# A change to a kernel

A Trainium2 kernel in raw Bass. Each change is traced through the code before it is run; then its result is given, and at the end why.

## The inputs

From the reference program:

~~~python
D_MODEL = 1024
BATCH = 1
SEQ = 256
DEPTH = 2
DEC_BATCH = 8
DEC_SEQ = 8
PAST_LEN = 256
PAGE_SIZE = 128
N_MIXERS = 2
N_ATTN_LAYERS = (DEPTH + 1) // 2
N_RET_LAYERS = DEPTH // 2
ATTN_HEADS = 16
ATTN_HEAD_DIM = 64
ATTN_WIDTH = ATTN_HEADS * ATTN_HEAD_DIM
IDX_HEADS = 8
IDX_DIM = 64
IDX_TOPK_MAX = 256
Q_BLOCK = 128
ROPE_THETA = 10000.0
ATTN_IN = 3 * ATTN_WIDTH + IDX_HEADS * IDX_DIM + IDX_DIM + IDX_HEADS
RET_HEADS = 4
RET_QK_DIM = D_MODEL // RET_HEADS
RET_V_DIM = 2 * D_MODEL // RET_HEADS
RET_CHUNK = 128
RET_IN = 2 * RET_HEADS * RET_QK_DIM + 2 * RET_HEADS * RET_V_DIM
N_EXPERTS = 16
N_GROUPS = 4
EXPERTS_PER_GROUP = N_EXPERTS // N_GROUPS
TOPK_EXPERTS = 2
EXPERT_DIM = D_MODEL // 2
DEEPNORM_ALPHA = (2 * DEPTH) ** 0.25
DEEPNORM_BETA = (8 * DEPTH) ** -0.25
LN_EPS = 1e-5
kernel_name = "hybrid_dsa_retention_moe_step"
F32 = jnp.float32
_drawn_inputs = setup_inputs
def setup_inputs(seed: int = 0) -> dict:
    key = jax.random.key(seed)
    ks = jax.random.split(key, 24)
    n_pages = PAST_LEN // PAGE_SIZE
    used = DEC_BATCH * n_pages
    pool = used + used // 4
    def nrm(k, shape, scale):
        return jax.random.normal(k, shape, F32) * scale
    return {
        'x_prompt': nrm(ks[0], (BATCH, SEQ, D_MODEL), 1.0),
        'x_sample': nrm(ks[1], (DEC_BATCH, DEC_SEQ, D_MODEL), 1.0),
        'cache_k': nrm(ks[2], (N_ATTN_LAYERS, pool, PAGE_SIZE, ATTN_HEADS, ATTN_HEAD_DIM), 1.0),
        'cache_v': nrm(ks[3], (N_ATTN_LAYERS, pool, PAGE_SIZE, ATTN_HEADS, ATTN_HEAD_DIM), 1.0),
        'cache_idx_k': nrm(ks[4], (N_ATTN_LAYERS, pool, PAGE_SIZE, IDX_DIM), 1.0),
        'state_ret': nrm(ks[5], (N_RET_LAYERS, DEC_BATCH, RET_HEADS, RET_QK_DIM, RET_V_DIM), 0.3),
        'page_table': jax.random.permutation(ks[6], pool)[:used].reshape(DEC_BATCH, n_pages).astype(jnp.int32),
        'w_in_attn': nrm(ks[7], (N_ATTN_LAYERS, D_MODEL, ATTN_IN), D_MODEL ** -0.5),
        'w_out_attn': nrm(ks[8], (N_ATTN_LAYERS, ATTN_WIDTH, D_MODEL), ATTN_WIDTH ** -0.5 * DEEPNORM_BETA),
        'w_in_ret': nrm(ks[9], (N_RET_LAYERS, D_MODEL, RET_IN), D_MODEL ** -0.5),
        'ret_norm_gain': 1.0 + nrm(ks[10], (N_RET_LAYERS, RET_HEADS * RET_V_DIM), 0.02),
        'w_out_ret': nrm(ks[11], (N_RET_LAYERS, RET_HEADS * RET_V_DIM, D_MODEL), (RET_HEADS * RET_V_DIM) ** -0.5 * DEEPNORM_BETA),
        'w_router': nrm(ks[12], (D_MODEL, N_EXPERTS), D_MODEL ** -0.5),
        'b_router': nrm(ks[13], (N_EXPERTS,), 0.01),
        'w_exp_gate': nrm(ks[14], (DEPTH, N_EXPERTS, D_MODEL, EXPERT_DIM), D_MODEL ** -0.5),
        'w_exp_up': nrm(ks[15], (DEPTH, N_EXPERTS, D_MODEL, EXPERT_DIM), D_MODEL ** -0.5),
        'w_exp_down': nrm(ks[16], (DEPTH, N_EXPERTS, EXPERT_DIM, D_MODEL), EXPERT_DIM ** -0.5 * DEEPNORM_BETA),
        'ln_gain': 1.0 + nrm(ks[17], (DEPTH, 2, D_MODEL), 0.02),
        'ln_bias': nrm(ks[18], (DEPTH, 2, D_MODEL), 0.02),
    }
def setup_inputs(seed=0):
    import zlib
    import numpy as np
    out = dict(_drawn_inputs(seed))
    spreads = {}
    factors = {'ret_norm_gain': 5.353}
    for name, (base, spread) in spreads.items():
        noise = np.random.default_rng([zlib.crc32(name.encode()), seed]).standard_normal(out[name].shape)
        drawn = base * np.exp(spread * noise) if base else spread * noise
        out[name] = __import__('jax').numpy.asarray(drawn.astype(out[name].dtype))
    for name, factor in factors.items():
        out[name] = (out[name] * factor).astype(out[name].dtype)
    return out
~~~

## The kernel

This version passes the check below. Parts that the changes do not touch are left out, as marked.

~~~python
from contextlib import ExitStack
import numpy as np
import concourse.bass as bass
from concourse import mybir
ALU = mybir.AluOpType
ACT = mybir.ActivationFunctionType
AX = mybir.AxisListType.X
F32 = mybir.dt.float32
F32R = mybir.dt.float32r
I32 = mybir.dt.int32
D = 1024
KC = D // 128
# ... lines 13 to 15 left out
ROWS = [128, 128, 64]
# ... lines 17 to 22 left out
NE, NGRP, EPG, ED = 16, 4, 4, 512
SLOTS = 64
# ... lines 25 to 36 left out
def plan_slots():
    place, before, high, high_before, held = {}, {}, {}, {}, {}
    def load(key, s):
        place[key], before[key], held[s] = s, held.get(s), key
# ... lines 41 to 87 left out
def last_product(unit):
    kind, u = unit
    if kind in ("moe0", "moe1"):
        p, what = u // 6, u % 6 // 2
        return (("gate", "up", "down")[what], int(kind[3]), p) + ((1,) if what == 2 else ())
    return {"in": ("in", IN_ORDER.index(u) if kind == "in" else 0, 2), "cache": ("pv_s", u), "out": ("proj", 0, 2, u),
            "rin": ("rin", u, 2), "rout": ("proj", 1, 2, u // 2)}[kind]
def psum_uses():
    count, use = [0] * 8, {}
    def take(key, bank):
        use[key] = (bank, count[bank])
        count[bank] += 1
    def turn(name):
        for t in range(3):
            for h in range(2):
                take((name, t, h), 2 * t + h)
    def moe(L):
# ... lines 105 to 119 stand in the diff
                    take(("scatter", L, p - 1, j), (6, 7, 5)[j % 3])
            take(("gturn", L, p), 4)
            take(("down", L, p, 0), 6)
            take(("down", L, p, 1), 7)
        for j in range(6):
            take(("scatter", L, NE // 2 - 1, j), (6, 7, 5)[j % 3])
# ... lines 126 to 132 left out
    turn("x0")
# ... lines 134 to 206 left out
USE = psum_uses()
# ... lines 208 to 260 left out
def nth(key, p):
    if isinstance(p, int):
        return USE[key(p)]
# ... lines 264 to 269 stand in the diff
        out[n] = view[:, at:at + w]
        at += w
    return out
class Chain:
    def __init__(self, eng, sem):
        self.eng, self.sem, self.n = eng, sem, 0
    def __call__(self, ins):
        self.n = self.n + 1
        ins.then_inc(self.sem, 1)
        self.eng.wait_ge(self.sem, self.n)
def build(nc, A, O):
    with ExitStack() as ctx:
        def sb(name, width, dt=F32, rows=128):
            return ctx.enter_context(nc.sbuf_tensor(name, [rows, width], dt))
        def sem(name):
            return ctx.enter_context(nc.semaphore(name))
        as_parts = {}
        def sb_with_parts(name, width):
            at = -(-nc.sbuf_base // 32) * 32
            a = sb(name, width)
            assert nc.sbuf_base == at + 4 * width
            as_parts[name] = nc.alloc_sbuf_tensor_at(name + "_parts", [128, width], F32R, offset=at)
            return a
# ... lines 293 to 299 stand in the diff
        stats = sb("stats", 3 * 12 + 3 * 2 + 3 * 4)
        epst = sb("epst", 1)
        pages = sb("pages", NSEQ * 2, I32, 1)
        most = sb("most", 4, I32, 1)
        wrt = sb("wrt", KC * NE)
        bro = sb("bro", NE)
        ARENA = 22030
        narrow = nc.alloc_sbuf_tensor_at("narrow_parts", [128, KC * W_KW], F32R, offset=-(-nc.sbuf_base // 32) * 32)
        arena = sb_with_parts("arena", ARENA)
        bank = [ctx.enter_context(nc.psum_tensor(f"bank{b}", [128, 512], F32)) for b in range(8)]
        X = Xt[:, :].rearrange("p (t d) -> p t d", t=3)
        XT = XTt[:, :].rearrange("p (c t) -> p c t", c=KC)
# ... lines 312 to 320 left out
        def part(width, start=None):
            if start is not None:
                at[0] = start
            a = arena[:, at[0]:at[0] + width]
            at[0] += width
            assert at[0] <= ARENA, at[0]
            return a
# ... lines 328 to 357 left out
        PT = part(1024).rearrange("p (b n) -> p b n", b=2)
        osel = part(256)
        O2 = part(64)
# ... lines 361 to 367 stand in the diff
        rt = [ys[:, i * 3 * NE:(i + 1) * 3 * NE] for i in range(8)]
        gatev = part(3 * NE).rearrange("p (t e) -> p t e", t=3)
        place = part(3 * NE).rearrange("p (t e) -> p t e", t=3)
        chosen = part(3 * NE).rearrange("p (t e) -> p t e", t=3)
# ... lines 372 to 379 stand in the diff
        v = part(3 * RH * RV).rearrange("p (t h n) -> p t h n", t=3, h=RH)
        kt_flat = part(3 * D)
        kt = kt_flat.rearrange("p (t h d) -> p t h d", t=3, h=RH)
# ... lines 383 to 390 left out
        kd = part(D).rearrange("p (h d) -> p h d", h=RH)
# ... lines 392 to 400 left out
        bank_full = [sem(f"bank_full{b}") for b in range(8)]
        bank_free = [sem(f"bank_free{b}") for b in range(8)]
        landed = [sem(f"landed{i}") for i in range(NRING)]
        state_stored = [sem(f"state_stored{s}") for s in range(NSEQ)]
        dve_step, act_step = sem("dve_step"), sem("act_step")
        x_in, com_in, attn_c_in, ret_c_in = sem("x_in"), sem("com_in"), sem("attn_c_in"), sem("ret_c_in")
        router_in, gain_in, pages_in = sem("router_in"), sem("gain_in"), sem("pages_in")
        ln_in = [sem(f"ln_in{j}") for j in range(4)]
        ik_in = sem("ik_in")
        bro_in = sem("bro_in")
        zeroed = sem("zeroed")
        e_used, re_used = sem("e_used"), sem("re_used")
        r_ready, rk_ready = sem("r_ready"), sem("rk_ready")
        tile_stored = [sem(f"tile_stored{t}") for t in range(3)]
        v_stored, y_stored = sem("v_stored"), sem("y_stored")
        relu_used, qib_ready, bias_ready = sem("relu_used"), sem("qib_ready"), sem("bias_ready")
        qb_ready, new_kt = sem("qb_ready"), sem("new_kt")
        max_s, exp_s, p_s, o2_s = sem("max_s"), sem("exp_s"), sem("p_s"), sem("o2_s")
        max_ready, exp_ready, p_ready = sem("max_ready"), sem("exp_ready"), sem("p_ready")
        var_ready, std_ready, x_ready, y_begun = sem("var_ready"), sem("std_ready"), sem("x_ready"), sem("y_begun")
# ... lines 421 to 426 stand in the diff
        qm_ready, kd_ready, go_ready = sem("qm_ready"), sem("kd_ready"), sem("go_ready")
        high_ready, low_ready, first_low_ready, x_high = (sem("high_ready"), sem("low_ready"), sem("first_low_ready"),
                                                          sem("x_high"))
        ro_high, ro_ready, rout_used = sem("ro_high"), sem("ro_ready"), sem("rout_used")
        extra_landed = [sem("extra_landed0"), sem("extra_landed1")]
        ys_high, oht_ready = sem("ys_high"), sem("oht_ready")
        half_ready, silu_ready = sem("half_ready"), sem("silu_ready")
        NIN = len(IN_ORDER)
        block = ctx.enter_context(nc.Block())
        NPAIR = NE // 2
        def wait_full(eng, *key):
            b, n = USE[key]
            eng.wait_ge(bank_full[b], n + 1)
            return bank[b]
        def wait_emptied(eng, *key):
            b, n = USE[key]
            eng.wait_ge(bank_free[b], n + 1)
# ... lines 444 to 485 left out
        def high_part(act, d):
# ... lines 487 to 489 left out
            for k in ([slice(0, 4), slice(4, 8)] if d == 0 else [slice(0, 8)]):
                act.activation(rounded(key)[:, k], weights(key)[:, k], ACT.Copy).then_inc(high_ready, 1)
        def low_part(pool, d):
            key = PARTED[d]
            pool.wait_ge(high_ready, d + 2)
            pool.tensor_tensor(single(weights(key)), weights(key), rounded(key), ALU.subtract).then_inc(low_ready, 1)
# ... lines 496 to 506 left out
        def expert_load(sp, L, j, p, parity=0):
# ... lines 508 to 514 left out
            if isinstance(p, int):
                src = expert_weights(L, what, 2 * p + j % 2)
                sp.wait_ge(bank_full[b], USE[last_product((f"moe{L}", 6 * (p - back) + j))][1] + 1)
            else:
                sp.wait_ge(bank_full[b], k - back * dn + 1)
# ... lines 520 to 538 left out
        def overflow_loads(sp, L):
            S = over[L]
            def body(n, b, e):
                for name, buf in (("gate", 0), ("up", 1), ("down", 0)):
                    src = A["w_exp_" + name][L, bass.ds(e, 1)].rearrange("o (k p) n -> p (o k) n", p=128)
                    sp.wait_ge(S["pe"], n * OV["pe"] + (3 if name == "down" else 1))
                    sp.dma_start(wover[buf].rearrange("p (k n) -> p k n", k=4 if name == "down" else KC), src).then_inc(S[name], 16)
            wait_full(sp, "gate", L, NPAIR - 1)
# ... lines 547 to 549 left out
        def _(sp):
            sp.dma_start(pages[0:1, :], A["page_table"].rearrange("s g -> (s g)").rearrange("(o s) -> o s", o=1)).then_inc(pages_in, 16)
            for t in range(3):
                sp.dma_start(X[0:ROWS[t], t, :], token_rows(A["x_p"], A["x_s"], t)).then_inc(x_in, 16)
            for kind, u in STREAM:
# ... lines 555 to 566 left out
                if kind == "cache":
                    if u == 0:
                        sp.wait_ge(pages_in, 16)
                    for g in range(2):
                        page = sp.value_load(pages[0:1, 2 * u + g:2 * u + g + 1], min_val=0, max_val=A["cache_k"].shape[1] - 1)
                        for j, cache in enumerate((A["cache_k"], A["cache_v"])):
                            src = cache[0, bass.ds(page, 1)].rearrange("o p h d -> p (o h d)")
                            sp.dma_start(slot(where)[:, (2 * j + g) * D:(2 * j + g + 1) * D], src).then_inc(landed[where], 16)
                    continue
                sp.dma_start(weights((kind, u)), unit_source(kind, u)).then_inc(landed[where], 16)
            overflow_loads(sp, 1)
        @block.gpsimd
        def _(pool):
# ... lines 580 to 585 stand in the diff
            pool.memset(epst[:, :], EPS).then_inc(zeroed, 1)
            pool.dma_start(bro[:, :], A["b_router"].rearrange("(o e) -> o e", o=1).to_broadcast([128, NE])).then_inc(bro_in, 16)
            for L in range(2):
                pool.memset(most[0:1, 2 + L:3 + L], 0).then_inc(over[L]["pe"], 1)
            pool.wait_ge(pages_in, 16)
            for s in range(NSEQ):
                for g in range(2):
                    page = pool.value_load(pages[0:1, 2 * s + g:2 * s + g + 1], min_val=0, max_val=A["cache_k"].shape[1] - 1)
                    src = A["cache_idx_k"][0, bass.ds(page, 1)].rearrange("o p d -> p (o d)")
# ... lines 595 to 598 left out
            for t in range(3):
                pool.wait_ge(r_ready, 3 + t + 1)
                pool.dma_start(token_rows(O["ik_p"], O["ik_s"], t), R[0:ROWS[t], t, 0:ID]).then_inc(tile_stored[t], 16)
            for d in (3, 4, 5):
                low_part(pool, d)
            for n in (4, 5):
# ... lines 605 to 607 left out
                for t in range(3):
                    pool.wait_ge(r_ready, 3 * n + t + 1)
                    pool.dma_start(token_rows(O["k_p"], O["k_s"], t)[:, (n - 4) * 512:(n - 3) * 512],
                                   R[0:ROWS[t], t, :]).then_inc(tile_stored[t], 16)
            for t in range(3):
                wait_emptied(pool, "in", 7, t)
                pool.dma_start(token_rows(O["v_p"], O["v_s"], t), V[0:ROWS[t], t, :]).then_inc(v_stored, 16)
            pool.wait_ge(relu_used, IH)
            wait_full(pool, "ikturn", NSEQ - 1)
            ln_load(0)
# ... lines 618 to 623 stand in the diff
            pool.dma_start(gain, A["ret_norm_gain"][0].rearrange("(c p) -> p c", p=128), allow_slow_non_contiguous=True).then_inc(gain_in, 16)
            for n in range(1, 8):
                low_part(pool, NIN + n)
            for s in range(NSEQ):
# ... lines 628 to 636 left out
            pool.wait_ge(kd_ready, NSEQ + 1)
            ln_load(2)
            for n in range(9, 16):
# ... lines 640 to 645 stand in the diff
            for t in range(3):
                pool.wait_ge(tile_stored[t], 3 * 16)
            for b in range(2):
# ... lines 649 to 652 left out
        def wait_expert_landed(eng, L, j, p, parity, half):
            if j >= 2:
                eng.wait_ge(landed[j], p * 16 + LANDED[f"moe{L}", j])
            elif parity:
                eng.wait_ge(extra_landed[j], half * 16 + (NPAIR // 2 * L + 1) * 16)
            else:
                eng.wait_ge(landed[j], half * 16 + LANDED[f"moe{L}", j])
# ... lines 660 to 662 left out
        def experts_pe(pe, L, fill, full):
            def nfill(key, p):
                b, n = nth(key, p)
                pe.wait_ge(bank_free[b], n)
                return bank[b]
            def nemptied(key, p):
                b, n = nth(key, p)
                pe.wait_ge(bank_free[b], n + 1)
# ... lines 671 to 673 left out
            ps = fill(("counts", L))
            pe.matmul(ps[:, 0:3 * NE], C["tri"], chosen.rearrange("p t e -> p (t e)"), start=True, stop=False)
            pe.matmul(ps[:, NE:3 * NE], ones[:, :], chosen[:, 0:2, :].rearrange("p t e -> p (t e)"), start=False, stop=False)
            pe.matmul(ps[:, 2 * NE:3 * NE], ones[:, :], chosen[:, 0, :], start=False, stop=True).then_inc(full(("counts", L)), 1)
            ps = fill(("totals", L))
# ... lines 679 to 696 stand in the diff
                    pe.wait_ge(bank_free[b], n)
                    t, h = j // 2, j % 2
                    r = ROWS[t]
# ... lines 700 to 708 stand in the diff
                        wait_expert_landed(pe, L, 2 * what + j, p, parity, half)
# ... lines 710 to 729 stand in the diff
                    r = ROWS[t]
                    last = pe.transpose(ps[:, t * 128:t * 128 + r], G[0:r, t].rearrange("p j s -> p (j s)"), ident[0:r, 0:r])
                last.then_inc(full(("gturn", L, 0)), 1)
                if not first:
                    scatter(p, lambda x: x - 1, range(3, 6))
                nemptied(lambda x: ("hturn", L, x), p)
                for j in range(2):
                    wait_expert_landed(pe, L, 4 + j, p, parity, half)
                for h in range(2):
                    ps = nfill(lambda x, h=h: ("down", L, x, h), p)
                    for k in range(4):
                        for j in range(2):
# ... lines 742 to 753 stand in the diff
            scatter(NPAIR, lambda x: x - 1)
            def over_body(n, b, e):
                S = over[L]
                def wait_step(eng, k):
                    pe.wait_ge(S[eng], n * OV[eng] + k)
                wait_step("dve", 2)
# ... lines 760 to 767 stand in the diff
                    wait_step(("gate", "up")[what], 16)
                    for k in range(KC):
                        last = pe.matmul(bank[2 + what][0:64, :], xs[:, k, 0:64], wover[what].rearrange("p (k n) -> p k n", k=KC)[:, k, :],
# ... lines 771 to 773 left out
                for m in range(4):
                    last = pe.transpose(bank[4][:, m * 128:(m + 1) * 128], hid[:, m * 128:(m + 1) * 128], ident)
                last.then_inc(S["pe"], 1)
                for t in range(3):
                    r = ROWS[t]
                    last = pe.transpose(bank[5][0:64, t * 128:t * 128 + r], G[0:r, t, 0, :], ident[0:r, 0:r])
                last.then_inc(S["pe"], 1)
                wait_step("act", 3)
                wait_step("down", 16)
# ... lines 783 to 796 left out
            with pe.If(any_over):
                for b in range(8):
                    last_use = max(n for key, (bb, n) in USE.items() if bb == b and before_overflow(key, L))
                    pe.wait_ge(bank_free[b], last_use + 1)
                overflow_loop(pe, over_body)
                pe.wait_ge(over[L]["dve"], (TOK // SLOTS - 1) * NE * OV["dve"])
        @block.tensor
        def _(pe):
            def fill(key):
                b, n = USE[key]
                if n:
                    pe.wait_ge(bank_free[b], n)
                return bank[b]
            def full(key):
                return bank_full[USE[key][0]]
# ... lines 812 to 887 left out
            for n in range(8):
# ... lines 889 to 891 left out
                for t in range(3):
                    halfway = None
                    if n == 0:
                        wait_emptied(pe, "x0", t, 1)
                        wait_emptied(pe, "x0", t, 0)
# ... lines 897 to 899 left out
                    project(fill(("in", n, t)), t, x_parts, parts(key), width_of(key), halfway=halfway).then_inc(full(("in", n, t)), 1)
# ... lines 901 to 1015 left out
            for u in range(2):
                wait_landed(pe, ("out", u))
                for t in range(3):
# ... lines 1019 to 1022 left out
                    project(fill(("proj", 0, t, u)), t, lambda t, _, k: oT[:, k, t * 128:t * 128 + ROWS[t]], [weights(("out", u))]).then_inc(full(("proj", 0, t, u)), 1)
# ... lines 1024 to 1026 left out
            for n in range(8):
                pe.wait_ge(low_ready, NIN + n)
                for t in range(3):
# ... lines 1030 to 1032 left out
                    project(fill(("rin", n, t)), t, x_parts, parts(("rin", n))).then_inc(full(("rin", n, t)), 1)
# ... lines 1034 to 1102 left out
            for n in range(4):
                pe.wait_ge(low_ready, NIN + 8 + n)
                for t in range(3):
                    project(fill(("rin", 8 + n, t)), t, x_parts, parts(("rin", 8 + n))).then_inc(full(("rin", 8 + n, t)), 1)
                    if n:
                        turn_o(n - 1, t)
            for u in range(2):
                banks = [fill(("proj", 1, t, u)) for t in range(3)]
                for kh in range(2):
# ... lines 1112 to 1119 left out
                    for t in range(3):
# ... lines 1121 to 1123 left out
                        elif t == 2:
                            last.then_inc(rout_used, 1)
            turn("x3", 6, route(1))
            experts_pe(pe, 1, fill, full)
        def norm_act(act, j):
            for t in range(3):
                act.wait_ge(var_ready, 3 * j + t + 1)
                r = ROWS[t]
                act.activation(sv[0:r, t, 0:1], mv[0:r, t, 1:2], ACT.Sqrt, bias=epst[0:r, 0:1]).then_inc(std_ready, 1)
        def experts_act(act, L):
            def nth_full(key, p):
                b, n = nth(key, p)
                act.wait_ge(bank_full[b], n + 1)
                return bank[b], bank_free[b]
            act.wait_ge(logit_max, L + 1)
# ... lines 1139 to 1156 stand in the diff
                if not (isinstance(p, int) and p == 0 and L == 0):
                    act.wait_ge(oht_ready, p + NPAIR * L)
                act.activation(GT[:, :], ps[:, 0:TOK], ACT.Copy, accum_out=gs).then_inc(free, 1)
                b, n = nth(lambda x: ("gturn", L, x), p)
                act.wait_ge(bank_free[b], n + 1)
# ... lines 1162 to 1172 stand in the diff
                         (2, lambda: act.activation(sil[0:64, :], bank[2][0:64, :], ACT.Silu)),
                         (4, lambda: act.activation(hT[:, :, 0:64], bank[4][:, :].rearrange("p (m s) -> p m s", m=4)[:, :, 0:64], ACT.Copy)),
                         (5, lambda: act.activation(GT[0:64, :], bank[5][0:64, 0:TOK], ACT.Copy)),
                         (6, lambda: act.activation(ys[0:64, 0:512], bank[6][0:64, :], ACT.Copy)),
                         (7, lambda: act.activation(ys[0:64, 512:1024], bank[7][0:64, :], ACT.Copy))]
# ... lines 1178 to 1183 left out
        def _(act):
            step = Chain(act, act_step)
            def copy(out, in_):
                return act.activation(out, in_, ACT.Copy)
# ... lines 1188 to 1219 left out
            act.dma_start(arena[:, 2 * D:2 * D + sum(ATTN_C.values())], A["c_attn"]).then_inc(attn_c_in, 16)
# ... lines 1221 to 1349 left out
            def round_gated(n, t):
                wait_emptied(act, "oturn", n, t)
                cols, high = gated_places(n, t)
                copy(single(high), rlow[n][:, :, cols]).then_inc(ro_high, 1)
# ... lines 1354 to 1371 left out
        def bass_step(a, start, count, stride, width):
            part, _ = a.ap[0], a.ap[1]
            return bass.AP(a.tensor, a.offset + start, [list(part), [stride, count], [1, width]])
        def experts_dve(dve, L, step):
            def nth_full(key, p):
                b, n = nth(key, p)
                dve.wait_ge(bank_full[b], n + 1)
                return bank[b], bank_free[b]
# ... lines 1380 to 1398 left out
            dve.tensor_copy(e3[0:64, 2, :], ps[0:64, 2 * NE:3 * NE]).then_inc(freed(("router", L)), 1)
            wait_emptied(dve, "router", L)
            step(dve.tensor_reduce(one[0], e3, AX, ALU.max))
            dve.tensor_tensor(e3, e3, over16(one[0]), ALU.subtract).then_inc(logit_max, 1)
# ... lines 1403 to 1433 left out
            step(dve.tensor_scalar(chosen, sel3, TAKEN, None, ALU.is_equal))
            step(dve.tensor_tensor(gatev, e3, chosen, ALU.mult))
            dve.tensor_tensor(chosen, chosen, over16(C["valid"]), ALU.mult).then_inc(chosen_ready, 1)
            step(dve.tensor_reduce(one[1], gatev, AX, ALU.add))
            step(dve.reciprocal(one[2], one[1]))
            step(dve.tensor_tensor(gatev, gatev, over16(one[2]), ALU.mult))
            ps = wait_full(dve, "counts", L)
            dve.wait_ge(chosen_ready, L + 1)
            dve.scalar_tensor_tensor(out=place, in0=ps[:, 0:3 * NE].rearrange("p (t e) -> p t e", t=3), scalar=1.0, in1=chosen,
                                     op0=ALU.add, op1=ALU.mult).then_inc(freed(("counts", L)), 1)
# ... lines 1444 to 1463 stand in the diff
                    t, h = j // 2, j % 2
# ... lines 1465 to 1488 stand in the diff
                for h in range(2):
                    ps, free = nth_full(lambda x, h=h: ("down", L, x, h), p)
                    dve.wait_ge(ys_high, p * 2 + (2 * NPAIR * L + h + 1))
                    half = slice(h * 512, (h + 1) * 512)
# ... lines 1493 to 1510 stand in the diff
            S = over[L]
# ... lines 1512 to 1518 stand in the diff
                for t in range(3):
                    last = dve.tensor_tensor(G[:, t, 0, :], OH[:, t, 0, :], gatev[:, t, bass.ds(e, 1)].to_broadcast([128, SLOTS]), ALU.mult)
                last.then_inc(S["dve"], 1)
                dve.wait_ge(S["pe"], n * OV["pe"] + 4)
                dve.wait_ge(S["act"], n * OV["act"] + 2)
                dve.tensor_tensor(hid[0:64, :], sil[0:64, :], bank[3][0:64, :], ALU.mult).then_inc(S["dve"], 1)
                for j in range(6):
                    dve.wait_ge(S["pe"], n * OV["pe"] + 9 + j)
                    t, h = j // 2, j % 2
                    y = Y[0:ROWS[t], t, h * 512:(h + 1) * 512]
                    dve.tensor_tensor(y, y, bank[OVER_BANK[j]][0:ROWS[t], :], ALU.add).then_inc(S["dve"], 1)
            with dve.If(overflow_any(dve, L)):
                overflow_loop(dve, over_body)
                dve.wait_ge(S["dve"], (TOK // SLOTS - 1) * NE * OV["dve"])
        @block.vector
        def _(dve):
            step = Chain(dve, dve_step)
            def rope(x, y, a, table, nh, d, r, used, ready):
                cos = table[0:r, 0, :].unsqueeze(1).to_broadcast([r, 2 * nh, d // 2])
# ... lines 1538 to 1587 left out
            def low_x(name, count):
                for t in range(3):
                    for h in range(2):
# ... lines 1591 to 1595 left out
                        dve.tensor_tensor(single(low), ps[:, :].rearrange("p (c t) -> p c t", c=4)[:, :, 0:r], single(high),
                                          ALU.subtract).then_inc(freed((name, t, h)), 1)
            low_x("x0", 0)
            for i, k in enumerate((slice(0, 4), slice(4, 8))):
                dve.wait_ge(high_ready, i + 1)
                w = weights(PARTED[0])[:, k]
                dve.tensor_tensor(single(w), w, rounded(PARTED[0])[:, k], ALU.subtract).then_inc(first_low_ready, 1)
# ... lines 1603 to 1606 left out
            dve.tensor_tensor(WP[0:64], AC["wsel"][0:64].rearrange("p (s t) -> p s t", s=NSEQ),
                              ps[0:64, 0:64].unsqueeze(1).to_broadcast([64, NSEQ, 64]), ALU.mult).then_inc(freed(("wspread",)), 1)
# ... lines 1609 to 1662 left out
            def scale(n):
# ... lines 1664 to 1668 left out
                dve.tensor_tensor(view, view, small[:, c + 6:c + 8].unsqueeze(2).to_broadcast([128, 2, nk]), ALU.mult).then_inc(p_ready, 1)
            for n in range(16):
# ... lines 1671 to 1677 left out
                dve.tensor_tensor(view, ps[:, 0:2 * nk].rearrange("p (j k) -> p j k", j=2),
                                  bias_p[:, qt, 0:nk].unsqueeze(1).to_broadcast([128, 2, nk]), ALU.add).then_inc(freed(("attn", qt, cc, par)), 1)
# ... lines 1680 to 1694 left out
            for s in range(NSEQ + 2):
# ... lines 1696 to 1723 left out
                if 0 < s <= NSEQ:
                    b = s - 1
                    ps = wait_full(dve, "pv_s", b)
                    dve.tensor_tensor(osel.rearrange("p (h d) -> p h d", h=4), ps[:, 0:256].rearrange("p (h d) -> p h d", h=4),
                                      AC["hsel"].unsqueeze(2).to_broadcast([128, 4, HD]), ALU.mult).then_inc(freed(("pv_s", b)), 1)
# ... lines 1729 to 1802 left out
            dve.tensor_tensor(kp, kp, RC["kdecay"].unsqueeze(2).to_broadcast([128, 2 * RH, RQ]), ALU.mult).then_inc(kd_ready, 1)
# ... lines 1804 to 1858 left out
            def gained(n, t):
# ... lines 1860 to 1865 left out
                dve.tensor_tensor(rlow[n][:, :, cols], ps[:, :].rearrange("p (c t) -> p c t", c=4)[:, :, 0:r],
                                  gain[:, 4 * n:4 * n + 4].unsqueeze(2).to_broadcast([128, 4, r]), ALU.mult).then_inc(freed(("oturn", n, t)), 1)
            def gated_low(n, t):
                dve.wait_ge(ro_high, 3 * n + t + 1)
                cols, high = gated_places(n, t)
                dve.tensor_tensor(single(rlow[n][:, :, cols]), rlow[n][:, :, cols], single(high),
                                  ALU.subtract).then_inc(ro_ready, 1)
# ... lines 1873 to 1914 left out
~~~

## The check

Each version is built for the chip and then run in the instruction-level simulator with its race detector on. The run must end, and the outputs must be finite and agree with the reference within bounds. A version can fail by a data race, a semaphore race, a deadlock, NaN or inf, wrong values, a read of memory that it has not written, or a refusal by the build. The simulator fills memory that was never written with NaN and refuses most reads of bytes that still belong to an earlier tile.

## Change 1, to the kernel above

~~~diff
--- before.py
+++ after.py
@@ -105,15 +105,15 @@
         take(("router", L), 6)
         take(("counts", L), 7)
         take(("totals", L), 4)
-        def gather(p):
-            take(("gather", L, p, 0), 0)
-            take(("gather", L, p, 1), 1)
+        def gather(g):
+            for q in range(4):
+                take(("gather", L, g, q), q % 2)
         gather(0)
         for p in range(NE // 2):
             take(("gate", L, p), 2)
             take(("up", L, p), 3)
-            if p < NE // 2 - 1:
-                gather(p + 1)
+            if p % 2 and p < NE // 2 - 1:
+                gather((p + 1) // 2)
             take(("hturn", L, p), 4)
             if p:
                 for j in range(6):
@@ -264,6 +264,12 @@
     (b, n1), (_, n2) = USE[key(1)], USE[key(2)]
     assert all(USE[key(i)] == (b, n1 + (i - 1) * (n2 - n1)) for i in range(1, NE // 2 - 1))
     return b, p * (n2 - n1) + (2 * n1 - n2)
+def nth_group(key, g):
+    if isinstance(g, int):
+        return USE[key(g)]
+    (b, n1), (_, n2) = USE[key(1)], USE[key(2)]
+    assert all(USE[key(i)] == (b, n1 + (i - 1) * (n2 - n1)) for i in range(1, NE // 4))
+    return b, g * (n2 - n1) + (2 * n1 - n2)
 def columns(view, names):
     out, at = {}, 0
     for n, w in names.items():
@@ -293,7 +299,7 @@
         def single(a):
             return bass.AP(as_parts[a.tensor.name][:, :].tensor, a.offset, [list(d) for d in a.ap])
         ring = sb_with_parts("ring", NRING * SLOT)
-        Xt = sb("Xt", 3 * D)
+        Xt = sb_with_parts("Xt", 3 * D)
         XTt = sb_with_parts("XTt", KC * TOK)
         com = sb("com", sum(COMMON.values()))
         ones = sb("ones", 128)
@@ -361,7 +367,7 @@
         rept = part(256).rearrange("p (b n) -> p b n", b=2)
         oT = XT
         Y = part(3 * D, 2 * D).rearrange("p (t d) -> p t d", t=3)
-        OH = part(3 * 128).rearrange("p (t j s) -> p t j s", t=3, j=2)
+        OH = part(3 * 256).rearrange("p (t j s) -> p t j s", t=3, j=4)
         G = part(3 * 128).rearrange("p (t j s) -> p t j s", t=3, j=2)
         GT = part(TOK)
         ys = part(D)
@@ -372,8 +378,10 @@
         yslow, OHT, gs = part(D), part(TOK), part(8)[:, 0:1]
         extra = [part(SLOT), part(SLOT)]
         wover = extra
-        xs = XTt[:, 0:KC * 128].rearrange("p (c s) -> p c s", c=KC)
-        sil, hid, hT = [XTt[:, KC * 128 + i * 512:KC * 128 + (i + 1) * 512] for i in range(3)]
+        XH = part(3 * D).rearrange("p (t d) -> p t d", t=3)
+        xs = XTt[:, 0:KC * 256].rearrange("p (c s) -> p c s", c=KC)
+        sil = XTt[:, KC * 256:KC * 256 + 512]
+        hid, hT = part(512), part(512)
         hT = hT.rearrange("p (m s) -> p m s", m=4)
         RC = columns(part(sum(RET_C.values()), 0), RET_C)
         at[0] = max(at[0], 2 * D)
@@ -421,6 +429,7 @@
         logit_max, logit_exp, chosen_ready, most_ready = (sem("logit_max"), sem("logit_exp"), sem("chosen_ready"),
                                                           sem("most_ready"))
         oh_ready, g_ready = sem("oh_ready"), sem("g_ready")
+        x_rounded, x_rest = sem("x_rounded"), sem("x_rest")
         over = [{e: sem(f"over_{e}{L}") for e in ("gate", "up", "down", "pe", "act", "dve")} for L in range(2)]
         sto_stored = [sem("sto_stored0"), sem("sto_stored1")]
         rvar, rstd, rnmr, o_ready = sem("rvar"), sem("rstd"), sem("rnmr"), sem("o_ready")
@@ -580,6 +589,14 @@
             def ln_load(j):
                 for dst, src in ((lng, A["ln_gain"]), (lnb, A["ln_bias"])):
                     pool.dma_start(dst, src[j // 2, j % 2:j % 2 + 1, :].to_broadcast([128, D])).then_inc(ln_in[j], 16)
+            def rest_of_x(L):
+                for t in range(3):
+                    r = ROWS[t]
+                    for h in range(2):
+                        wait_full(pool, f"x{2 * L + 1}", t, h)
+                    pool.wait_ge(x_rounded, 3 * L + t + 1)
+                    pool.wait_ge(y_begun, 3 * L + t + 1)
+                    pool.tensor_tensor(single(X[0:r, t, :]), X[0:r, t, :], single(XH[0:r, t, :]), ALU.subtract).then_inc(x_rest, 1)
             pool.memset(ones[:, :], 1.0).then_inc(zeroed, 1)
             pool.memset(qib, 0.0).then_inc(zeroed, 1)
             pool.memset(QB, 0.0).then_inc(zeroed, 1)
@@ -618,6 +635,7 @@
             pool.wait_ge(v_stored, 3 * 16)
             pool.wait_ge(x_ready, 3)
             ln_load(1)
+            rest_of_x(0)
             low_part(pool, NIN)
             pool.wait_ge(x_ready, 6)
             pool.dma_start(arena[:, 0:sum(RET_C.values())], A["c_ret"]).then_inc(ret_c_in, 16)
@@ -640,6 +658,7 @@
                 low_part(pool, NIN + n)
             pool.wait_ge(x_ready, 9)
             ln_load(3)
+            rest_of_x(1)
             for t in range(3):
                 pool.wait_ge(x_ready, 9 + t + 1)
                 pool.dma_start(token_rows(O["y_p"], O["y_s"], t), X[0:ROWS[t], t, :]).then_inc(y_stored, 16)
@@ -679,18 +698,19 @@
             for u in range(3):
                 last = pe.matmul(ps[:, 0:NE], ones[:, :], chosen[:, u, :], start=(u == 0), stop=(u == 2))
             last.then_inc(full(("totals", L)), 1)
-            def gather(p, q):
-                key = (lambda i: lambda x: ("gather", L, x + (0 if q is None else 1), i))
-                x = p if q is None else q
-                pe.wait_ge(oh_ready, p + (NPAIR * L + 1))
-                for h in range(2):
-                    ps = nfill(key(h), x) if q is not None else fill(("gather", L, 0, h))
-                    for c in range(4):
+            def gather(g):
+                pe.wait_ge(oh_ready, g + (NPAIR // 2 * L + 1))
+                for q in range(4):
+                    b, n = nth_group(lambda x, q=q: ("gather", L, x, q), g)
+                    pe.wait_ge(bank_free[b], n)
+                    for c in range(2):
                         for t in range(3):
-                            r, d = ROWS[t], slice((4 * h + c) * 128, (4 * h + c + 1) * 128)
-                            last = pe.matmul(ps[:, c * 128:(c + 1) * 128], X[0:r, t, d], OH[0:r, t].rearrange("p j s -> p (j s)"),
-                                             start=(t == 0), stop=(t == 2))
-                    last.then_inc(full(("gather", L, 0, h)), 1)
+                            r, d = ROWS[t], slice((2 * q + c) * 128, (2 * q + c + 1) * 128)
+                            to = single(OH[0:r, t].rearrange("p j s -> p (j s)"))
+                            for i, x in enumerate((XH, X)):
+                                last = pe.matmul(bank[b][:, c * 256:(c + 1) * 256], single(x[0:r, t, d]), to,
+                                                 start=(t == i == 0), stop=(t == 2 and i == 1))
+                    last.then_inc(bank_full[b], 1)
             def scatter(q, key_p, tiles=range(6)):
                 for j in tiles:
                     b, n = nth(lambda x, j=j: ("scatter", L, key_p(x), j), q)
@@ -700,9 +720,15 @@
                     to, half = single(OHT[:, t * 128:t * 128 + r]), slice(h * 512, (h + 1) * 512)
                     pe.matmul(bank[b][0:r, :], to, single(ys[:, half]), start=True, stop=False)
                     pe.matmul(bank[b][0:r, :], to, single(yslow[:, half]), start=False, stop=True).then_inc(bank_full[b], 1)
-            def pair(p, parity, half, first=False, final=False):
-                for h in range(2):
-                    nemptied(lambda x, h=h: ("gather", L, x, h), p)
+            def scatter_after_down(p):
+                nemptied(lambda x: ("down", L, x - 1, 0), p)
+                nemptied(lambda x: ("down", L, x - 1, 1), p)
+                scatter(p, lambda x: x - 1, range(3))
+            def pair(p, parity, half, group, first=False, final=False):
+                if not parity:
+                    for q in range(4):
+                        b, n = nth_group(lambda x, q=q: ("gather", L, x, q), group)
+                        pe.wait_ge(bank_free[b], n + 1)
                 for what in range(2):
                     ps = nfill(lambda x: (("gate", "up")[what], L, x), p)
                     for j in range(2):
@@ -710,20 +736,21 @@
                     for k in range(KC):
                         for j in range(2):
                             w = extra[j].rearrange("p (k n) -> p k n", k=KC) if parity and what == 0 else expert_slot(2 * what + j)
-                            last = pe.matmul(ps[64 * j:64 * j + 64, :], xs[:, k, 64 * j:64 * j + 64], w[:, k, :],
+                            x0 = 128 * parity + 64 * j
+                            last = pe.matmul(ps[64 * j:64 * j + 64, :], xs[:, k, x0:x0 + 64], w[:, k, :],
                                              start=(k == 0), stop=(k == KC - 1))
                     last.then_inc(full((("gate", "up")[what], L, 0)), 1)
-                if not final:
-                    gather(p + 1, p)
+                if parity and not final:
+                    gather(group + 1)
+                elif not first and not final:
+                    scatter_after_down(p)
                 nemptied(lambda x: ("up", L, x), p)
                 ps = nfill(lambda x: ("hturn", L, x), p)
                 for m in range(4):
                     last = pe.transpose(ps[:, m * 128:(m + 1) * 128], hid[:, m * 128:(m + 1) * 128], ident)
                 last.then_inc(full(("hturn", L, 0)), 1)
-                if not first:
-                    nemptied(lambda x: ("down", L, x - 1, 0), p)
-                    nemptied(lambda x: ("down", L, x - 1, 1), p)
-                    scatter(p, lambda x: x - 1, range(3))
+                if parity or final:
+                    scatter_after_down(p)
                 pe.wait_ge(g_ready, p + (NPAIR * L + 1))
                 ps = nfill(lambda x: ("gturn", L, x), p)
                 for t in range(3):
@@ -742,12 +769,13 @@
                             last = pe.matmul(ps[64 * j:64 * j + 64, :], hT[:, k, 64 * j:64 * j + 64],
                                              expert_slot(4 + j)[:, k, h * 512:(h + 1) * 512], start=(k == 0), stop=(k == 3))
                     last.then_inc(full(("down", L, 0, h)), 1)
-            gather(0, None)
-            pair(0, 0, 0, first=True)
+            pe.wait_ge(x_rest, 3 * (L + 1))
+            gather(0)
+            pair(0, 0, 0, 0, first=True)
             with pe.Fori(0, NPAIR // 2 - 1) as i:
-                pair(i * 2 + 1, 1, i)
-                pair(i * 2 + 2, 0, i + 1)
-            pair(NPAIR - 1, 1, NPAIR // 2 - 1, final=True)
+                pair(i * 2 + 1, 1, i, i)
+                pair(i * 2 + 2, 0, i + 1, i + 1)
+            pair(NPAIR - 1, 1, NPAIR // 2 - 1, NPAIR // 2 - 1, final=True)
             nemptied(lambda x: ("gturn", L, x), NPAIR - 1)
             for h in range(2):
                 nemptied(lambda x, h=h: ("down", L, x, h), NPAIR - 1)
@@ -760,8 +788,9 @@
                 for c in range(KC):
                     for t in range(3):
                         r = ROWS[t]
-                        last = pe.matmul(bank[0][:, c * 64:(c + 1) * 64], X[0:r, t, c * 128:(c + 1) * 128], OH[0:r, t, 0, :],
-                                         start=(t == 0), stop=(t == 2))
+                        for i, x in enumerate((XH, X)):
+                            last = pe.matmul(bank[0][:, c * 64:(c + 1) * 64], single(x[0:r, t, c * 128:(c + 1) * 128]),
+                                             single(OH[0:r, t, 0, :]), start=(t == i == 0), stop=(t == 2 and i == 1))
                 last.then_inc(S["pe"], 1)
                 wait_step("act", 1)
                 for what in range(2):
@@ -1139,18 +1168,22 @@
             act.activation(rt[0], rt[0], ACT.Exp).then_inc(logit_exp, 1)
             act.wait_ge(x_ready, 6 * L + 3)
             for t in range(3):
+                act.activation(single(XH[0:ROWS[t], t, :]), X[0:ROWS[t], t, :], ACT.Copy).then_inc(x_rounded, 1)
                 act.activation(Y[0:ROWS[t], t, :], X[0:ROWS[t], t, :], ACT.Copy, scale=ALPHA).then_inc(y_begun, 1)
-            def columns_in(key, p):
-                ps, free = nth_full(key, p)
-                act.activation(xs[:, 4:8, :], ps[:, :].rearrange("p (c s) -> p c s", c=4), ACT.Copy).then_inc(free, 1)
-            def pair(p, final=False):
+            def columns_in(g):
+                for q in (1, 3):
+                    b, n = nth_group(lambda x, q=q: ("gather", L, x, q), g)
+                    act.wait_ge(bank_full[b], n + 1)
+                    act.activation(xs[:, 2 * q:2 * q + 2, :], bank[b][:, :].rearrange("p (c s) -> p c s", c=2),
+                                   ACT.Copy).then_inc(bank_free[b], 1)
+            def pair(p, gathered=None):
                 ps, free = nth_full(lambda x: ("gate", L, x), p)
                 if not (isinstance(p, int) and p == 0):
                     b, n = nth(lambda x: ("up", L, x), p)
                     act.wait_ge(bank_free[b], n)
                 act.activation(sil, ps[:, :], ACT.Silu).then_inc(free, 1)
-                if not final:
-                    columns_in(lambda x: ("gather", L, x + 1, 1), p)
+                if gathered is not None:
+                    columns_in(gathered)
                 ps, free = nth_full(lambda x: ("hturn", L, x), p)
                 act.activation(hT, ps[:, :].rearrange("p (m s) -> p m s", m=4), ACT.Copy).then_inc(free, 1)
                 ps, free = nth_full(lambda x: ("gturn", L, x), p)
@@ -1162,11 +1195,12 @@
                 for h in range(2):
                     ps, free = nth_full(lambda x, h=h: ("down", L, x, h), p)
                     act.activation(single(ys[:, h * 512:(h + 1) * 512]), ps[:, :], ACT.Identity, scale=gs).then_inc(ys_high, 1)
-            columns_in(lambda x: ("gather", L, x, 1), 0)
+            columns_in(0)
             pair(0)
-            with act.Fori(1, NPAIR - 1) as p:
-                pair(p)
-            pair(NPAIR - 1, final=True)
+            with act.Fori(0, NPAIR // 2 - 1) as i:
+                pair(i * 2 + 1, i + 1)
+                pair(i * 2 + 2)
+            pair(NPAIR - 1)
             S = over[L]
             def over_body(n, b, e):
                 moves = [(1, lambda: act.activation(xs[:, :, 0:64], bank[0][:, :].rearrange("p (c s) -> p c s", c=KC), ACT.Copy)),
@@ -1444,20 +1478,23 @@
             wait_emptied(dve, "counts", L)
             step(dve.tensor_scalar(place, place, 1.0, None, ALU.subtract))
             iota = C["iota"]
-            def onehots(p):
-                for t in range(3):
-                    last = dve.tensor_tensor(OH[:, t], iota[:, 0:SLOTS].unsqueeze(1).to_broadcast([128, 2, SLOTS]),
-                                             place[:, t, pair_of(p)].unsqueeze(2).to_broadcast([128, 2, SLOTS]), ALU.is_equal)
+            def onehots(g):
+                four_of = slice(4 * g, 4 * g + 4) if isinstance(g, int) else bass.ds(g * 4, 4)
+                for t in range(3):
+                    last = dve.tensor_tensor(single(OH[:, t]), iota[:, 0:SLOTS].unsqueeze(1).to_broadcast([128, 4, SLOTS]),
+                                             place[:, t, four_of].unsqueeze(2).to_broadcast([128, 4, SLOTS]), ALU.is_equal)
                 last.then_inc(oh_ready, 1)
-            def gates(p):
-                for t in range(3):
-                    last = dve.tensor_tensor(G[:, t], OH[:, t], gatev[:, t, pair_of(p)].unsqueeze(2).to_broadcast([128, 2, SLOTS]), ALU.mult)
+            def gates(p, parity):
+                for t in range(3):
+                    last = dve.tensor_tensor(G[:, t], OH[:, t, 2 * parity:2 * parity + 2], gatev[:, t, pair_of(p)].unsqueeze(2).to_broadcast([128, 2, SLOTS]), ALU.mult)
                 last.then_inc(g_ready, 1)
             def pair_of(p):
                 return slice(2 * p, 2 * p + 2) if isinstance(p, int) else bass.ds(p * 2, 2)
-            def columns_in(key, p):
-                ps, free = nth_full(key, p)
-                dve.tensor_copy(xs[:, 0:4, :], ps[:, :].rearrange("p (c s) -> p c s", c=4)).then_inc(free, 1)
+            def columns_in(g):
+                for q in (0, 2):
+                    b, n = nth_group(lambda x, q=q: ("gather", L, x, q), g)
+                    dve.wait_ge(bank_full[b], n + 1)
+                    dve.tensor_copy(xs[:, 2 * q:2 * q + 2, :], bank[b][:, :].rearrange("p (c s) -> p c s", c=2)).then_inc(bank_free[b], 1)
             def add_rows(key_p, p):
                 for j in range(6):
                     ps, free = nth_full(lambda x, j=j: ("scatter", L, key_p(x), j), p)
@@ -1465,24 +1502,26 @@
                     r = ROWS[t]
                     y = Y[0:r, t, h * 512:(h + 1) * 512]
                     dve.tensor_tensor(y, y, ps[0:r, :], ALU.add).then_inc(free, 1)
-            def pair(p, first=False, final=False):
-                if not final:
-                    nth_full(lambda x: ("gather", L, x, 0), p)
-                    nth_full(lambda x: ("gather", L, x, 1), p)
+            def pair(p, parity, group, first=False, final=False):
+                if parity and not final:
+                    for q in (2, 3):
+                        b, n = nth_group(lambda x, q=q: ("gather", L, x, q), group)
+                        dve.wait_ge(bank_full[b], n + 1)
                     dve.wait_ge(g_ready, p + (NPAIR * L + 1))
-                    onehots(p + 1)
+                    onehots(group + 1)
                 ps, free = nth_full(lambda x: ("up", L, x), p)
                 b, n = nth(lambda x: ("gate", L, x), p)
                 dve.wait_ge(bank_free[b], n + 1)
                 dve.tensor_tensor(hid, sil, ps[:, :], ALU.mult).then_inc(free, 1)
-                if not final:
-                    columns_in(lambda x: ("gather", L, x + 1, 0), p)
+                if parity and not final:
+                    columns_in(group + 1)
                 if not first:
                     add_rows(lambda x: x - 1, p)
                 if not final:
                     nth_full(lambda x: ("gturn", L, x), p)
-                    dve.wait_ge(oh_ready, p + (NPAIR * L + 2))
-                    gates(p + 1)
+                    if parity:
+                        dve.wait_ge(oh_ready, group + (NPAIR // 2 * L + 2))
+                    gates(p + 1, 1 - parity)
                 b, n = nth(lambda x: ("gturn", L, x), p)
                 dve.wait_ge(bank_free[b], n + 1)
                 dve.tensor_scalar(single(OHT[:, :]), GT[:, :], 0.0, None, ALU.is_gt).then_inc(oht_ready, 1)
@@ -1493,18 +1532,19 @@
                     dve.scalar_tensor_tensor(out=single(yslow[:, half]), in0=ps[:, :], scalar=gs, in1=single(ys[:, half]),
                                              op0=ALU.mult, op1=ALU.subtract).then_inc(free, 1)
             onehots(0)
-            dve.wait_ge(oh_ready, NPAIR * L + 1)
-            gates(0)
+            dve.wait_ge(oh_ready, NPAIR // 2 * L + 1)
+            gates(0, 0)
             ps = wait_full(dve, "totals", L)
             dve.tensor_reduce(one[7][:, 0:1], ps[:, 0:NE], AX, ALU.max).then_inc(freed(("totals", L)), 1)
             wait_emptied(dve, "totals", L)
             dve.tensor_copy(most[0:1, L:L + 1], one[7][0:1, 0:1]).then_inc(most_ready, 1)
-            columns_in(lambda x: ("gather", L, x, 0), 0)
-            pair(0, first=True)
+            columns_in(0)
+            pair(0, 0, 0, first=True)
             dve.wait_ge(y_begun, 3 * (L + 1))
-            with dve.Fori(1, NPAIR - 1) as p:
-                pair(p)
-            pair(NPAIR - 1, final=True)
+            with dve.Fori(0, NPAIR // 2 - 1) as i:
+                pair(i * 2 + 1, 1, i)
+                pair(i * 2 + 2, 0, i + 1)
+            pair(NPAIR - 1, 1, NPAIR // 2 - 1, final=True)
             add_rows(lambda x: x - 1, NPAIR)
             for j in range(3, 6):
                 wait_emptied(dve, "scatter", L, NPAIR - 1, j)
@@ -1512,7 +1552,7 @@
             def over_body(n, b, e):
                 dve.wait_ge(S["pe"], n * OV["pe"] + 1)
                 for t in range(3):
-                    last = dve.tensor_tensor(OH[:, t, 0, :], iota[:, bass.ds(b * SLOTS, SLOTS)],
+                    last = dve.tensor_tensor(single(OH[:, t, 0, :]), iota[:, bass.ds(b * SLOTS, SLOTS)],
                                              place[:, t, bass.ds(e, 1)].to_broadcast([128, SLOTS]), ALU.is_equal)
                 last.then_inc(S["dve"], 1)
                 dve.wait_ge(S["dve"], n * OV["dve"] + 1)
~~~

### Trace

1. Hunks in order.
- `psum_uses`: gather becomes four uses per group of two pairs, banks 0,1,0,1.
- `nth_group`: new index helper.
- `Xt` gets an F32R alias.
- `OH` grows to 3\*256.
- Arena gains `XH` (3072) and `hid`, `hT` (512 each). `xs` is 8\*256, and `sil` follows it in `XTt`.
- Semaphores `x_rounded` and `x_rest` are added.
- Pool: `rest_of_x`, called twice.
- PE: grouped gather in F32R over `XH` and `X`, `scatter_after_down`, pair order, loop calls, overflow gather.
- ACT: `XH` copy, `columns_in` for q=1,3, loop of two pairs.
- DVE: group onehots, gates by parity, `columns_in` for q=0,2, loop of two pairs, overflow `OH` write.

2. Arena space. `Y` starts at 2048 and ends at 5120; `OH` ends at 5888, `G` 6272, `GT` (320) 6592, `ys` 7616, three 48-wide parts 7760, `yslow` 8784, `OHT` 9104, `gs` 9112. An expert slot is 8\*512 = 4096, so the extras end at 17304, `XH` at 20376, `hid` and `hT` at 21400. The assert allows 22030. `xs` takes 2048 and `sil` 512, together 2560 = KC\*TOK with TOK 320. Both fit. The `Xt` alias has the same row length, so `single(X[...])` addresses the same bytes.

3. Bank counts. Let bank 0 have base B at group 0. q0 gets B, q2 gets B+1; group 1 is taken at p=1 with B+2 and B+3, then groups 2 and 3 at p=3 and p=5. Between them only banks 2 to 7 are taken. `nth_group` gives n1 + 2(g-1), so a runtime g=0 in the DVE loop (`group` = i = 0) yields B+1 for q2, which is right although the assert covers only 1 to 3. Bank 0 is freed only by DVE and bank 1 only by ACT, one increment per fill: eight fills, eight frees. No count is off.

4. Does the new gather read `X` before it is split? ACT writes `XH[t]` (`x_rounded`), then copies to `Y` (`y_begun`). Pool waits for both transposes of that tile (`wait_full(pool, f"x{2 * L + 1}", t, h)`), `x_rounded` 3L+t+1 and `y_begun` 3L+t+1, then writes X in place as F32R. PE waits `x_rest` 3 or 6. The three printed readers of the old X (transpose, `XH` copy, `Y` copy) are all waited for. The final `y` stores wait for `x_ready` 9+t+1, after the last norm rewrites X. Closed by those waits.

5. Can Pool block in a cycle? For L=0 it needs the x1 transposes, then ACT past `logit_max` 1. In the printed lines those come from PE and DVE routing work, and `low_part(pool, NIN)` comes after. For L=1 it has passed `x_ready` 9, which is the same threshold ACT uses (6L+3). No printed cycle.

6. Operand legality. The Pool subtract is SBUF to SBUF with an F32R output, the form of `low_part`; GpSimd touches no PSUM. PE operands are both F32R: `XH` by ACT, X by Pool, `OH` by DVE `single(OH[:, t])`, and the overflow write is changed too. `OH` holds 0 or 1, exact. High plus residual restores X closely, so the values stay near the fp32 gather. Output is 256 columns at `c * 256`, two per 2 KiB bank.

7. Accumulation flags. For c=0, start is set at t=0,i=0 and five more products add. c=1 sets start again. The Trainium skill's PSUM page says this clears the bank's bits but not its data, and the c=0 group is already complete. The overflow form has eight such successive groups. Closed.

8. PE trips. Trip p=0: gather(0) issues q0 and q1, q2 waits for DVE to free q0, q3 for ACT to free q1. DVE `columns_in(0)` and ACT `columns_in(0)` do so. p=0 reads `xs` columns 0..127 after all four frees. p=1 (i=0) reads 128..255 = experts 2 and 3, matching `2p+j`. Then gather(1) waits `oh_ready` 2. p=2 waits the four frees of group 1. Last loop trip i=2: gather(3), then p=6. p=7 is final, with no gather. Right.

9. Is `xs` overwritten while pair 1 still reads it? DVE copies q0 after `hid`, which waits for `up` full of p=1. ACT copies q1 only after gather q1 is full, and that gather is issued after the up matmuls; the TensorE page says matmuls complete in program order. Closed for both engines.

10. Does gather(1) q2 deadlock? It needs DVE's copy of q0, which needs `hid`, which needs ACT's `sil` and `up` full. ACT does `sil` before `columns_in`, and PE has issued gate and up already. No cycle.

11. `OH` reuse. At p=1 DVE waits gather group 0 q2 and q3 full and `g_ready` 2 (gates(0), gates(1)), then writes onehots(1). Gates(2) waits `oh_ready` 2 in layer 0; at p=5 it waits 4. In layer 1 the base is 4. gates(1,1) at p=0 uses `OH[..., 2:4]` of group 0, already waited for. `G` is rewritten only after `gturn` full. Slices end at 16 in both `4g+4` and `2p+2`. Closed.

12. Scatter moved ahead of `hturn` in even pairs. It waits `down` p-1 both freed; DVE frees these after `oht_ready` and `ys_high` of p-1, needing nothing of PE's pair p. Bank 6 order remains scatter j0, j3, down; bank 4 is separate. Tiles 3 to 5 need the first ones freed by `add_rows`, after `hid`. In odd pairs the scatter follows `hturn` as before. `hT` is written after `hturn` p full, hence after down p-1; `hid` after `up` p full, hence after `hturn` p-1.

13. ACT trips: pairs (1, group 1), 2, (3, group 2), 4, (5, group 3), 6, then 7 with none. This matches PE and DVE. `sil` waits for the previous `up` free.

14. Overflow: `xs[:, :, 0:64]` now has stride 256 in both the move and the product. `hid[:, ...]` is read on 128 rows, and pairs wrote all 128 earlier. `before_overflow` is left out.

15. Who else uses arena 17304..21400 when ACT writes `XH`? V, R and the retention stores may lie there; Pool waits `v_stored` only on its own queue, and `tile_stored` at the end. An unfinished store DMA there would race with the `XH` copy. The placement lines are left out, so no overlap can be shown. The shift of the extras by 384 columns has the same unseen side.

16. Weighing: counts, orders and shapes close on the printed lines. The riskiest new access is Pool's in-place write of X, closed by the `x1`/`x3` full waits, `x_rounded` and `y_begun`, with PE held by `x_rest`. The residual doubt is a race over the new arena columns. The forecast is a pass.

Verdict before the run: it passes the check (chance of passing: 69 in 100).

### Result

The version read memory that it had not written, or went out of bounds.

~~~text
RuntimeError: Attempt to read data for sbuf tensor arena (id: 21) accessed memory that's potentially conflicting with
  - arena_parts_53 (line 297, 
~~~

## Trying a fix

The message, cut after `line 297`, says that a read through `arena` (id 21) met bytes held by `arena_parts_53`. Counting lines, 297 in the failing version is the `alloc_sbuf_tensor_at` of `sb_with_parts`, the F32R alias over the same bytes. The change makes `onehots` write `single(OH[:, t])`, so the bytes of `OH` belong to the alias. `gates(0, 0)` then waits for `oh_ready`, which orders the two, but reads `OH[:, t, 2 * parity:2 * parity + 2]` through `arena`. The wait cannot change whose bytes they are. `over_body` repeats the slip: it writes `single(OH[:, t, 0, :])` and reads `OH[:, t, 0, :]` for `G`. A repair must read through the tensor that wrote. Making the writes plain would take the F32R writer away from the gather, so both reads get `single`.

~~~diff
--- before.py
+++ after.py
@@ -1487,5 +1487,5 @@
             def gates(p, parity):
                 for t in range(3):
-                    last = dve.tensor_tensor(G[:, t], OH[:, t, 2 * parity:2 * parity + 2], gatev[:, t, pair_of(p)].unsqueeze(2).to_broadcast([128, 2, SLOTS]), ALU.mult)
+                    last = dve.tensor_tensor(G[:, t], single(OH[:, t, 2 * parity:2 * parity + 2]), gatev[:, t, pair_of(p)].unsqueeze(2).to_broadcast([128, 2, SLOTS]), ALU.mult)
                 last.then_inc(g_ready, 1)
             def pair_of(p):
@@ -1558,5 +1558,5 @@
                 dve.wait_ge(S["dve"], n * OV["dve"] + 1)
                 for t in range(3):
-                    last = dve.tensor_tensor(G[:, t, 0, :], OH[:, t, 0, :], gatev[:, t, bass.ds(e, 1)].to_broadcast([128, SLOTS]), ALU.mult)
+                    last = dve.tensor_tensor(G[:, t, 0, :], single(OH[:, t, 0, :]), gatev[:, t, bass.ds(e, 1)].to_broadcast([128, SLOTS]), ALU.mult)
                 last.then_inc(S["dve"], 1)
                 dve.wait_ge(S["pe"], n * OV["pe"] + 4)
~~~

Every printed read of `OH` now goes through the alias that wrote it, at the same offsets and strides. The values 0 and 1 are exact, and `gated_low` already mixes an fp32 with an F32R input on the same engine. No count or space moves. What remains is a fault that the early stop hid, most likely a race over the new arena columns of `XH`, `hid` and `hT`, whose earlier users are partly left out. That keeps the forecast a moderate pass. Chance of passing: 77 in 100.

The patched version passed the check.

The run bears out both hunks together; neither was run alone, whether the overflow body ran is not shown, and the patched version was not run on a chip. The patch quiets the check: `gates` and `over_body` read the same bytes, holding 0 or 1, at the same offsets under the same waits. Nothing is given up, and the printed code shows no further plain read of `OH`. The doubt about the new arena columns rested on left-out lines.

## Why change 1 failed

The check refuses most reads of bytes that were last written under another tensor laid over the same place. Before the change `onehots` and `gates` both used plain `OH`, and so did the two overflow lines, so the names agreed.

On a chip (not run) the code gives the same bytes at the same offset, and the `oh_ready` or `S["dve"]` wait orders write before read, as the Trainium skill's VectorE page requires for a same-engine read after write. Only the checker objects.

The trace in hindsight. Step 6 fell short. It quoted the new write, `single(OH[:, t])`, confirmed that PE reads `OH` as F32R, noted "the overflow write is changed too", and stopped before DVE's own reads. Step 11 then followed `gates` for order and slices but did not ask under which tensor name it reads. Step 14 likewise passed over the read of `OH[:, t, 0, :]` for `G` in the overflow body. Step 16 therefore named the wrong access as the riskiest, Pool's write of X, and forecast a pass.

The residual worry of step 15, a race over the arena columns of `XH`, did not show: the patched version keeps that placement and passes. That settles nothing about a chip. The arena sums of step 2, the bank counts of step 3 and the `oh_ready` values of step 11 recount correctly.

To carry over. When a change moves a buffer's write to an overlaid tensor, list every reader of that buffer on every engine, the writing engine included, and check that each reads under the name that last wrote the bytes it reads.
